# A change to a kernel

A Trainium2 kernel in Tile. Each change is traced through the code before it is run; then its result is given, and at the end why.

## The inputs

From the reference program:

~~~python
D_MODEL = 1024
BATCH = 1
SEQ = 256
DEPTH = 2
PLE_DIM = 256
MIX_WIDTH = D_MODEL
RET_HEAD_DIM = 128
RET_HEADS = (MIX_WIDTH // 2) // RET_HEAD_DIM
RET_WIDTH = RET_HEADS * RET_HEAD_DIM
MOBA_HEAD_DIM = 128
MOBA_HEADS = (MIX_WIDTH - RET_WIDTH) // MOBA_HEAD_DIM
MOBA_WIDTH = MOBA_HEADS * MOBA_HEAD_DIM
SPLIT_SIZES = [RET_WIDTH] * 4 + [MOBA_WIDTH] * 4
IN_WIDTH = sum(SPLIT_SIZES)
RET_CHUNK = 128
MOBA_BLOCK = 256
MOBA_TOPK = 3
MOBA_Q_CHUNK = 64
N_BUCKETS = 32
MAX_DISTANCE = 2048
ROPE_THETA = 10000.0
EPS = 1e-6
NEG_INF = -1e30
kernel_name = "hymba_retention_moba_hybrid"
_drawn_inputs = setup_inputs
def setup_inputs(seed: int = 0) -> dict:
    key = jax.random.key(seed)
    ks = jax.random.split(key, 12)
    f = jnp.float32
    nrm = jax.random.normal
    return {
        "x": nrm(ks[0], (BATCH, SEQ, D_MODEL), f),
        "p": nrm(ks[1], (DEPTH, BATCH, SEQ, PLE_DIM), f),
        "norm_g": 1.0 + 0.02 * nrm(ks[2], (DEPTH, D_MODEL), f),
        "w_in": nrm(ks[3], (DEPTH, D_MODEL, IN_WIDTH), f) * D_MODEL ** -0.5,
        "ret_norm_g": 1.0 + 0.02 * nrm(ks[4], (DEPTH, RET_WIDTH), f),
        "q_norm_g": 1.0 + 0.02 * nrm(ks[5], (DEPTH, MOBA_HEAD_DIM), f),
        "k_norm_g": 1.0 + 0.02 * nrm(ks[6], (DEPTH, MOBA_HEAD_DIM), f),
        "rel_bias": 0.5 * nrm(ks[7], (N_BUCKETS, MOBA_HEADS), f),
        "w_out": nrm(ks[8], (DEPTH, MIX_WIDTH, D_MODEL), f) * MIX_WIDTH ** -0.5,
        "w_ple": nrm(ks[9], (DEPTH, PLE_DIM, D_MODEL), f) * PLE_DIM ** -0.5,
        "ple_norm_g": 1.0 + 0.02 * nrm(ks[10], (DEPTH, D_MODEL), f),
        "w_ple_gate": nrm(ks[11], (DEPTH, D_MODEL, D_MODEL), f) * D_MODEL ** -0.5,
    }
def setup_inputs(seed=0):
    import zlib
    import numpy as np
    out = dict(_drawn_inputs(seed))
    spreads = {}
    factors = {'ret_norm_g': 5.927,
     'q_norm_g': 8.0,
     'k_norm_g': 8.0,
     'ple_norm_g': 4.621,
     'rel_bias': 5.015}
    for name, (base, spread) in spreads.items():
        noise = np.random.default_rng([zlib.crc32(name.encode()), seed]).standard_normal(out[name].shape)
        drawn = base * np.exp(spread * noise) if base else spread * noise
        out[name] = __import__('jax').numpy.asarray(drawn.astype(out[name].dtype))
    for name, factor in factors.items():
        out[name] = (out[name] * factor).astype(out[name].dtype)
    return out
~~~

## The kernel

This version passes the check below. Parts that the changes do not touch are left out, as marked.

~~~python
import collections
import math
from contextlib import ExitStack
import numpy as np
import concourse.bass as bass
import concourse.tile as tile
from concourse import mybir
from concourse._compat import with_exitstack
F32 = mybir.dt.float32
F32R = mybir.dt.float32r
U16 = mybir.dt.uint16
AF = mybir.ActivationFunctionType
ALU = mybir.AluOpType
AX = mybir.AxisListType
P = 128
D = 1024
S = 256
MT = S // P
KT = D // P
DEPTH = 2
H = 4
DH = 128
GW = 512
PLE = 256
N_BUCKETS = 32
MAX_DISTANCE = 2048
ROPE_THETA = 10000.0
EPS = 1e-6
NEG_INF = -1e30
RQ, RK, RV, RZ, MQ, MK, MV, MZ = range(8)
ORDER = (MQ, MK, RQ, RK, MZ, MV, RV, RZ)
WARM = 9
SPAN = 384
C_ROT = 0
C_DEC = MT * 2 * DH
C_END = C_DEC + H * 256
BLOCK = GW + S
Q_NG = 0
Q_RG = Q_NG + DEPTH * KT
Q_QG = Q_RG + DEPTH * H
Q_KG = Q_QG + DEPTH
Q_END = Q_KG + DEPTH
FIRST = 2 * S + Q_END
EARLY = {0: FIRST, "late": S, ("K", 0): GW, 1: BLOCK, ("K", 1): GW, **{k: BLOCK for k in range(2, KT)}}
PE, ACT, DVE, POOL, SP = range(5)
ROW = 0.227
LANES, LINE = 4, 4
TILE = 12 * ROW
HOP = 0.15
TURN = 0
AHEAD = 1.6
U_BUFS, W_BUFS, T_BUFS = 3, 2, 3
BUFS = dict(T=T_BUFS, V=1, G=1, PS=1)
S_BUFS, H_BUFS = 9, 5
LIFT = {}
class Chain:
    count = collections.Counter()
    def __init__(self, gen, key, at):
        self.gen, self.key, self.ready, self.done, self.on = gen, key, at, False, None
        self.name = gen.__name__, Chain.count[gen.__name__]
        Chain.count[gen.__name__] += 1
        self.next()
    def due(self):
        return (self.key() if callable(self.key) else self.key) + LIFT.get(self.name, 0.0)
    def next(self):
        try:
            self.want = next(self.gen)
        except StopIteration:
            self.want, self.done = None, True
class Mark:
    done, ready = False, 0.0
class Flow:
    def __init__(self, slots):
        self.clock = {PE: 0.0, ACT: 3.0, DVE: 1.0, POOL: 1.0, SP: 0.7}
        self.dma = 0.0
        self.live = []
        self.free_at = {k: [0.0] * n for k, n in slots.items()}
        self.lent, self.lending = [], False
        self.loaded, self.after_turn = 0.0, False
        self.end = 0.0
    def begin(self, gen, key, at=None):
        c = Chain(gen, key, self.clock[PE] + HOP if at is None else at)
        if not c.done:
            self.live.append(c)
        return c
    def reach(self, mark):
        mark.done, mark.ready = True, self.end
    def soon(self, slack):
        return self.clock[PE] + slack
    def can(self, c):
        eng, cost, take, after, mb = c.want
# ... lines 92 to 110 left out
    def backlog(self):
        return 9.0 if self.dma < 14 else 1.6 if self.dma < 60 else 0.7
    def pick(self):
        by = {}
# ... lines 115 to 119 left out
        for eng, cs in by.items():
# ... lines 121 to 125 left out
        start, eng, cs = best
        return start, min((c for r, c in cs if r <= start), key=Chain.due)
    def lay(self, start, c):
        eng, cost, take, after, mb = c.want
# ... lines 130 to 139 left out
        self.end = self.clock[eng] = start + cost
        c.ready, c.on = self.end, eng
# ... lines 142 to 155 left out
    def free(self, name, at=None):
        self.free_at[name].append(self.end if at is None else at)
    def lend(self, *names):
        t = self.end + 1e-6 * len(self.lent)
        for n in names:
            t = max(t, min(self.free_at[n]))
            self.free_at[n].remove(min(self.free_at[n]))
        self.back(names, t)
    def back(self, names, at):
        if names is None:
            self.free("w", at)
        elif self.lending:
            at += 1e-7
            self.free("w", at)
            self.lent.append((at, names))
        else:
            for n in names:
                self.free(n, at)
    def run(self):
        while (p := self.pick()) is not None and p[0] <= self.clock[PE]:
            self.lay(*p)
    def row(self, us):
        self.run()
        self.clock[PE] += us
    def force(self):
        p = self.pick()
        assert p is not None, [c.want for c in self.live]
        self.lay(*p)
    def need(self, c):
        while not c.done:
            self.force()
        self.clock[PE] = max(self.clock[PE], c.ready + HOP)
    def take(self, name):
        while not self.free_at[name]:
            self.force()
        t = min(self.free_at[name])
        self.free_at[name].remove(t)
        self.clock[PE] = max(self.clock[PE], t)
    def drain(self):
        while self.live:
            self.force()
def ask(eng, cost, take=(), after=(), mb=None):
    return eng, cost, take, after, mb
@with_exitstack
def tile_hybrid_trunk(ctx: ExitStack, tc: tile.TileContext, early, x, pT, ple_g, rel_bias,
                      w_in, w_out, w_ple, w_gate, consts, out):
    nc = tc.nc
    E_ = mybir.EngineType
    ctx.enter_context(tc.manual_schedule(engines={E_.PE, E_.SP, E_.Activation, E_.DVE, E_.Pool}))
    def pool(name, bufs, space=None):
        kw = {} if space is None else {"space": space}
        return ctx.enter_context(tc.tile_pool(name=name, bufs=bufs, **kw))
    Chain.count.clear()
    flow = Flow(dict(wst=S_BUFS, w=H_BUFS, tmp=4, tok=3, u16=U_BUFS, w16=W_BUFS, T=T_BUFS, PS=1, V=1, G=1, K2=1, Q2=1, acc=4, mix=4))
    cp = pool("cp", 1)
    cq = pool("cq", 1)
    wst_p = pool("wst", S_BUFS)
    wh_p = pool("wh", H_BUFS)
    wl_p = pool("wl", H_BUFS)
    cr = pool("cr", 1)
    act_p = pool("act", 2)
    cs = pool("cs", 1)
    ct = pool("ct", 1)
    xp = pool("xp", 1)
    big = pool("big", T_BUFS)
    tmp_p = pool("tmp", 4)
    tok_p = pool("tok", 3)
    sm = pool("sm", 4)
    acc_p = pool("acc", 4, bass.MemoryType.PSUM)
    mix_p = pool("mix", 4, bass.MemoryType.PSUM)
    dram = pool("dram", 1, bass.MemoryType.DRAM)
    def small(n, name):
        return sm.tile([P, n], F32, name=name)
    par = cp.tile([P, Q_END], F32, name="par")
    warm = small(1, "warm")
    nc.vector.memset(warm, 0.0)
    nc.scalar.activation(warm, warm, AF.Tanh)
    ones = nc.const_aps.tensor(1.0, (P, GW), mybir.dt.bfloat16)
    ps0 = mix_p.tile([P, GW], F32, name="mix")
    for i in range(WARM):
        nc.tensor.matmul(ps0, ones[:, :P], ones, start=True, stop=True)
    flow.clock[PE] = 4.3
    x_t = xp.tile([P, MT, D], F32, name="x_t")
    cst = cp.tile([P, C_END], F32, name="cst")
    neghalf = cq.tile([P, 8], F32, name="neghalf")
    nc.vector.memset(neghalf, -0.5)
    rb = cr.tile([H, N_BUCKETS], F32, name="rb")
    cq.tile([P, 16], F32, name="gap")
    cs.tile([P, 48], F32, name="gap")
    ct.tile([P, 48], F32, name="gap")
    nc.scalar.dma_start(rb, rel_bias)
    qkg = cq.tile([P, DEPTH], F32, name="qkg")
    rot = cst[:, C_ROT:C_DEC].rearrange("p (m t d) -> p m t d", m=MT, t=2)
    dec = cst[:, C_DEC:C_END].rearrange("p (h n) -> p h n", h=H)
    tbias = cp.tile([P, H, S], F32, name="tb")
    def load(dst, src, mb, after=()):
        def gen():
            yield ask(SP, 0.45, after=after, mb=mb)
            nc.sync.dma_start(dst(), src())
            yield ask(SP, 0.0)
        return gen()
    class Stage:
        all, skip = [], 0
        def __init__(self, src):
            self.names = [None, None]
            self.i = len(Stage.all)
            Stage.all.append(self)
            self.parts = [None, None]
            self.chains = [None, None]
            self.src = src
            self.lead = [9.3] * 2
            if src is not None:
                for c in range(self.skip, 2):
                    self.chains[c] = flow.begin(self.gen(c), lambda c=c: due(2 * self.i + c) - self.lead[c], 0.0)
        def gen(self, c):
            yield ask(SP, 0.42, take=("wst",), mb=0.5)
            s = wst_p.tile([P, 2, GW], F32, name="wst")
            nc.sync.dma_start(s, self.src[:, 2 * c:2 * c + 2])
            self.lead[c] = 9.6
            yield ask(ACT, 0.955, take=("w",))
            self.names[c] = names = flow.got
            if names == ("K2",):
                both = big.tile([P, 2, 2, GW], F32R, name="K2", bufs=1)
                hi, lo = both[:, 0], both[:, 1]
            else:
                hi, lo = (big.tile([P, 2, GW], F32R, name=n, bufs=BUFS[n]) for n in names) if names else (
                    wh_p.tile([P, 2, GW], F32R, name="wh"), wl_p.tile([P, 2, GW], F32R, name="wl"))
            nc.scalar.copy(hi, s)
            self.lead[c] = 5.7
            yield ask(DVE, 1.135)
# ... lines 286 to 288 left out
        def part(self, c):
            now[0] = max(now[0], 2 * self.i + c)
            flow.need(self.chains[c])
            return self.parts[c]
        def free(self, c):
            flow.back(self.names[c], flow.clock[PE])
    now = [0]
    def due(i):
        return flow.clock[PE] + (i - now[0]) * TILE
    class Parts:
        def __init__(self):
            self.both = act_p.tile([P, KT, 2, S], F32R, name="a")
            self.hi, self.lo = self.both[:, :, 0], self.both[:, :, 1]
            self.made = {}
        def of(self, m, k):
            return (v[:, k, m * P:(m + 1) * P] for v in (self.hi, self.lo))
        def need(self, m, k):
            if (m, k) in self.made:
                flow.need(self.made.pop((m, k)))
    def columns(w, sl):
        t0, t1 = sl.start // P, sl.stop // P
        return bass.AP(tensor=w.tensor, offset=w.offset + (LANES - 1 - t0) * LINE,
                       ap=[w.ap[0], [-LINE, t1 - t0], [LANES * LINE, P // LINE], [1, LINE]])
    def lanes(w):
        return columns(w, slice(0, GW))
    def line_half(w, c0):
        return bass.AP(tensor=w.tensor, offset=w.offset + c0 + (LANES - 1) * LINE,
                       ap=[w.ap[0], [-LINE, LANES], [LANES * LINE, S // LANES // LINE], [1, LINE]])
    def mm3(ps, a, m, k, stage, kk, start, stop, cols=slice(0, GW)):
        a.need(m, k)
        wh, wl = stage.part(kk // 2)[kk % 2]
        ah, al = a.of(m, k)
        flow.row(3 * ROW * (cols.stop - cols.start) / GW)
        wh, wl = (lanes(w) if cols.stop - cols.start == GW else line_half(w, cols.start) for w in (wh, wl))
        nc.tensor.matmul(ps, ah, wh, start=start, stop=False)
        nc.tensor.matmul(ps, ah, wl, start=False, stop=False)
        nc.tensor.matmul(ps, al, wh, start=False, stop=stop)
    def bank(pool, name):
        flow.take(name)
        return pool.tile([P, GW], F32, name=name)
    groups = []
    def tick():
        while groups:
            conds, fn, banks, margin = groups[0]
            cs = [c for f in conds for c in f()]
            if any(c is None for c in cs) or not all(c.done and c.ready + margin <= flow.clock[PE] for c in cs):
                return
            if sum(t + (0 if conds else margin) <= flow.clock[PE] for t in flow.free_at["mix"]) < banks:
                return
            groups.pop(0)
            fn()
    def force_groups():
        while groups:
            conds, fn, *_ = groups.pop(0)
            for f in conds:
                for c in f():
                    flow.need(c)
            fn()
    a0 = Parts()
    gains = {}
    def early_block(key):
        at = sum(EARLY[k] for k in list(EARLY)[:list(EARLY).index(key)])
        return early[:, at:at + EARLY[key]]
    def first_block(k, home, at):
        b = home[:, at:at + BLOCK]
        w = b[:, :GW] if k else home[:, at:at + 2 * FIRST].rearrange("p (t n) -> p t n", t=2)[:, :, :S].rearrange("p t (l n) -> p t l n", n=2 * LINE)
        src = b[:, GW:] if k else home[:, at + S:at + 2 * S]
        n = BLOCK if k else FIRST
        yield ask(SP, 0.43, mb=n / 2048)
        nc.sync.dma_start(home[:, at:at + n], early_block(k))
        yield ask(ACT, 0.62 if k else 0.36, take=() if k % 2 else ("w",))
        if k == 0:
            gains["g"] = home[:, at + 2 * S:at + FIRST]
            nc.gpsimd.tensor_copy(par, gains["g"])
        if k % 2 == 0:
            firsts["w"] = wh_p.tile([P, 2, GW], F32R, name="wh"), wl_p.tile([P, 2, GW], F32R, name="wl")
        hi, lo = firsts[k, "w"] = [v[:, k % 2] for v in firsts["w"]]
        if k:
            nc.scalar.copy(hi, w)
            firsts[k, "lo"] = flow.begin(first_low(k, w, hi, lo), k - 19.7, flow.end + HOP)
        else:
            firsts["split"] = [v.rearrange("p (l t n) -> p t l n", t=2, n=2 * LINE) for v in (hi, lo)]
            nc.scalar.copy(firsts["split"][0][:, 0], w[:, 0])
        g = gains["g"][:, Q_NG + k:Q_NG + k + 1]
        if k < 3:
            yield ask(DVE, 0.35)
            nc.vector.tensor_scalar(a0.hi[:, k], src, g, None, op0=ALU.mult)
        else:
            yield ask(ACT, 0.45)
            nc.scalar.activation(a0.hi[:, k], src, AF.Copy, scale=g)
        firsts[k, "a"] = flow.begin(first_input(k, src, g), k - (19.6 if k > 1 else 19.9), flow.end)
    def late_columns(home):
        w = home[:, :2 * FIRST].rearrange("p (t n) -> p t n", t=2)[:, :, :S]
        yield ask(SP, 0.43, mb=S / 2048)
        nc.sync.dma_start(w[:, 1], early_block("late"))
        w = w.rearrange("p t (l n) -> p t l n", n=2 * LINE)
        yield ask(ACT, 0.36)
        hi, lo = firsts["split"]
        nc.scalar.copy(hi[:, 1], w[:, 1])
        firsts[0, "lo"] = flow.begin(first_low(0, w, hi, lo), -19.7, flow.end + HOP)
    def key_block(k):
        yield ask(SP, 0.43, take=() if k else ("wst",), mb=0.25)
        if not k:
            firsts["K"] = wst_p.tile([P, 2, GW], F32, name="wst")
        src = firsts["K"][:, k]
        nc.sync.dma_start(src, early_block(("K", k)))
        yield ask(ACT, 0.62 if k else 0.36, take=() if k else ("w",))
        if not k:
            firsts["Kw"] = wh_p.tile([P, 2, GW], F32R, name="wh"), wl_p.tile([P, 2, GW], F32R, name="wl")
        hi, lo = firsts["K", k, "w"] = [v[:, k] for v in firsts["Kw"]]
        if k:
            nc.scalar.copy(hi, src)
            firsts["K", k, "lo"] = flow.begin(key_low(k, src, hi, lo), k - 19.3, flow.end + HOP)
        else:
            firsts["K", k, "half"] = flow.begin(key_half(src, hi, lo), -19.65, flow.end - 0.36)
            nc.scalar.copy(hi[:, :S], src[:, :S])
    def key_half(src, hi, lo):
        yield ask(DVE, 0.35)
        nc.vector.tensor_copy(hi[:, S:], src[:, S:])
        firsts["K", 0, "lo"] = flow.begin(key_low(0, src, hi, lo), -19.6, flow.end + HOP)
    def key_low(k, src, hi, lo):
        yield ask(DVE, 0.605)
        nc.vector.tensor_tensor(lo, src, hi.bitcast(F32), op=ALU.subtract)
        if k:
            flow.free("wst")
    def first_done(k):
        firsts["left", k] = firsts.get(("left", k), 2) - 1
        if k >= 4 and not firsts["left", k]:
            flow.free("wst")
    def first_low(k, w, hi, lo):
        yield ask(DVE, 0.605)
        nc.vector.tensor_tensor(lo, w, hi.bitcast(F32), op=ALU.subtract)
        first_done(k)
    def first_input(k, src, g):
        yield ask(DVE, 0.4)
        nc.vector.scalar_tensor_tensor(a0.lo[:, k], src, g, a0.hi[:, k].bitcast(F32),
                                       op0=ALU.mult, op1=ALU.subtract)
        first_done(k)
    firsts = {}
    class FirstStage(Stage):
        def __init__(self, src, skip):
            self.skip = skip
            super().__init__(src)
    def first_rows(k, ps, start, stop, key=()):
        now[0] = max(now[0], k // 2 + (k > 1))
        flow.need(firsts[key + (k,)])
        wh, wl = firsts[key + (k, "w")]
        if key + (k, "half") in firsts:
            flow.need(firsts[key + (k, "half")])
        rows = [(("lo", "hi"), wh, (k, "a")), (("hi", "lo"), wl, key + (k, "lo"))]
        order = [(("hi", "hi"), wh, None)] + (rows if k < 2 or key else rows[::-1])
        for i, (which, w, c) in enumerate(order):
            if c:
                flow.need(firsts[c])
            halves = k + i == 0 and not key
            for j, sl in enumerate([slice(S, GW), slice(0, S)] if halves else [slice(0, GW)]):
                if j:
                    flow.need(firsts["late"])
                for m in range(MT):
                    flow.row(0.12 if halves else ROW)
                    nc.tensor.matmul(ps[m][:, sl], (a0.lo if which[0] == "lo" else a0.hi)[:, k, m * P:(m + 1) * P],
                                     columns(w, sl), start=start and i + j == 0, stop=stop and i == 2)
    def first_blocks():
        home, at = act_p.tile([P, KT, 2, S], F32, name="a").rearrange("p k t s -> p (k t s)"), 0
        for k in range(KT):
            if k >= 4:
                flow.take("wst")
                home, at = wst_p.tile([P, 2, GW], F32, name="wst").rearrange("p k n -> p (k n)"), 0
            firsts[k,] = flow.begin(first_block(k, home, at), k - 20.0, 0.0)
            if k == 0:
                firsts["late"] = flow.begin(late_columns(home), -19.95, 0.0)
            if k < 2:
                firsts["K", k] = flow.begin(key_block(k), k - 19.5, 0.0)
            at += BLOCK if k else 2 * FIRST
    first_blocks()
    S_IN, S_OUT, S_PLE, S_GATE = {}, {}, {}, {}
    PF, PH, GB = {}, {}, {}
    for l in range(DEPTH):
        pairs_in = [(g, half) for g in ORDER for half in range(2)]
        if l:
            pairs_in[:4] = [(g, half) for half in range(2) for g in ORDER[:2]]
        for g, half in pairs_in:
            skip = l == 0 and {MQ: 2, MK: 1 - half}.get(g, 0)
            S_IN[l, g, half] = FirstStage(w_in[l, g, half], skip) if skip else Stage(w_in[l, g, half])
        for half in (1, 0):
            for n in range(2):
                S_OUT[l, n, half] = Stage(w_out[l, n, half])
        S_PLE[l] = Stage(w_ple[l])
        for n in range(2):
            for half in range(2):
                S_GATE[l, n, half] = Stage(w_gate[l, n, half])
    L_X = flow.begin(load(lambda: x_t, lambda: x, 1.0), 20.2, 0.0)
    bd = dram.tile([H, SPAN], F32, name="bd")
    bt = tbias.rearrange("p h s -> p (h s)")[:H, :SPAN]
    def bias():
        yield ask(POOL, 0.5)
        nc.gpsimd.memset(bt, NEG_INF)
        runs = [_bucket(i) for i in range(S)]
        exact = N_BUCKETS // 2
        nc.gpsimd.tensor_copy(bt[:, P - 1:P - 1 + exact], rb[:, :exact])
        for b in range(exact, max(runs) + 1):
            i, n = runs.index(b), runs.count(b)
            nc.gpsimd.tensor_copy(bt[:, P - 1 + i:P - 1 + i + n], rb[:, b:b + 1].to_broadcast([H, n]))
        yield ask(POOL, 2.5)
        yield ask(POOL, 1.0)
        nc.gpsimd.dma_start(bd, bt)
        yield ask(POOL, 2.0)
        yield ask(SP, 0.39, mb=1.2)
        shifts = bass.AP(tensor=bd.tensor, offset=bd.offset, ap=[[1, P], [SPAN, H], [1, S]])
        nc.sync.dma_start(tbias, shifts)
        yield ask(SP, 0.0)
    L_B = flow.begin(bias(), 44.7, 3.0)
    L_ROT = flow.begin(load(lambda: cst[:, :C_DEC], lambda: consts[:, :C_DEC], 0.25), 22.9, 0.0)
    L_DEC = flow.begin(load(lambda: cst[:, C_DEC:], lambda: consts[:, C_DEC:], 0.5), 75.0, 60.0)
    def halves(src, name):
        yield ask(ACT, 0.95, take=("u16",))
        u = tok_p.tile([P, 2, GW], U16, name="u16", bufs=U_BUFS)
        nc.scalar.copy(u, src.bitcast(U16).rearrange("p (n t) -> p t n", t=2))
        if name:
            flow.free(name)
        return u
    def turned(u, raw, take=()):
        yield ask(SP, 1.25, take=("w16",), mb=TURN)
        w = tok_p.tile([P, 2, 4, P], U16, name="w16", bufs=W_BUFS)
        nc.sync.dma_start(w.rearrange("p t h k -> p (t h) k"), u.rearrange("p t n -> p (t n)"),
                          transpose=True)
        dst = None
        for t in range(2):
            yield ask(DVE, 0.35, take=() if t else take)
            if not t:
                flow.free("u16")
                dst = raw()
            v = dst[:, t]
            nc.vector.tensor_copy(v, w[:, t].rearrange("p (h b) k -> p h (b k)", h=v.shape[1]))
        flow.free("w16")
    def to_parts(a, m, k0, u, g=None):
        box = []
        def raw():
            box.append(tmp_p.tile([P, GW], F32, name="tmp"))
            return box[0].bitcast(U16).rearrange("p (j k t) -> p t j k", j=4, t=2)
        yield from turned(u, raw, ("tmp",))
        src = box[0].rearrange("p (k t) -> p k t", k=4)
# ... lines 531 to 534 left out
        h = a.hi[:, k0:k0 + 4, m * P:(m + 1) * P]
        nc.scalar.copy(h, src)
        yield ask(DVE, 0.605)
        nc.vector.tensor_tensor(a.lo[:, k0:k0 + 4, m * P:(m + 1) * P], src, h.bitcast(F32), op=ALU.subtract)
        flow.free("tmp")
    def made(a, m, k0, c):
        for k in range(k0, k0 + 4):
            a.made[m, k] = c
        return c
    def rsqrt(dst, src, scale, us):
        n = src.shape[-1]
        t = small(8, "rs_t")
        yield ask(DVE, 0.1)
        nc.vector.tensor_scalar(t[:, :n], src, scale, EPS, op0=ALU.mult, op1=ALU.add)
        yield ask(POOL, us)
        nc.gpsimd.tensor_tensor(dst, t[:, :n], neghalf[:, :n], op=ALU.pow)
    def squares(srcs, t, bank=None):
        for j, s in enumerate(srcs):
            yield ask(ACT, 0.62, take=("tmp",))
            junk = tmp_p.tile([P, GW], F32, name="tmp")
            nc.scalar.activation(junk, s, AF.Square, accum_out=t[:, j:j + 1])
            flow.free("tmp")
    def summed(t):
        r = small(1, "ssq1")
        yield ask(DVE, 0.1)
        nc.vector.tensor_tensor(r, t[:, 0:1], t[:, 1:2], op=ALU.add)
        return r
    E, ST_X = {}, {}
    DONE = [[[Mark() for _ in range(2)] for _ in range(MT)] for _ in range(DEPTH)]
    def x_stats(l, m, after=()):
        t = small(2, "ssq")
        yield ask(ACT, 0.0, after=after)
        yield from squares([x_t[:, m, :GW], x_t[:, m, GW:]], t)
        ss = yield from summed(t)
        e = small(1, "epsx")
        yield ask(DVE, 0.1)
        nc.vector.tensor_scalar(e, ss, EPS / D, EPS * EPS, op0=ALU.mult, op1=ALU.add)
        ST_X[l, m, "e"] = e
        ST_X[l, m] = flow.begin(x_scale(l, m, ss), flow.soon(4 if l else 0.3), flow.end)
    def x_scale(l, m, ss):
        r, h, r2 = (small(1, n) for n in ("rstd", "hr", "rstd2"))
        yield from rsqrt(r, ss, 1.0 / D, 0.55)
        yield ask(DVE, 0.1)
        nc.vector.tensor_scalar(h, r, 0.5, None, op0=ALU.mult)
        yield ask(DVE, 0.1)
        nc.vector.tensor_tensor(r2, r, r, op=ALU.mult)
        ST_X[l, m, "v"] = r, h, r2
    def embed(l):
# ... lines 583 to 585 left out
        E[l] = xp.tile([P, MT, D], F32, name="E")
# ... lines 587 to 614 left out
    L_PF, L_GB = {}, {}
    def load_p(l):
        if not l:
            PF["all"] = cp.tile([P, DEPTH, 2, S], F32, name="pf")
            L_PF["all"] = flow.begin(load(lambda: PF["all"], lambda: pT, 0.5), flow.soon(20))
        PF[l], L_PF[l] = PF["all"][:, l], L_PF["all"]
        GB[l] = cp.tile([P, D], F32, name="gb")
        L_GB[l] = flow.begin(load(lambda: GB[l], lambda: ple_g[l][None, :].to_broadcast([P, D]), 0.5),
                             flow.soon(25))
        ph = cp.tile([P, 2, S], F32R, name="ph")
        pl = cp.tile([P, 2, S], F32R, name="pl")
        def split():
            yield ask(ACT, 0.53, after=(L_PF[l],))
            nc.scalar.copy(ph, PF[l])
            yield ask(DVE, 0.605)
            nc.vector.tensor_tensor(pl, PF[l], ph.bitcast(F32), op=ALU.subtract)
        PH[l] = ph, pl, flow.begin(split(), flow.soon(60))
    def layer(l, aT):
        last = l == DEPTH - 1
        T, TC, V, G, VC, GC = {}, {}, {}, {}, {}, {}
        K2, Q2 = {}, {}
        VA = {g: Mark() for g in (MV, RV)}
        def stats(m):
            return ST_X[l, m, "v"]
        def need_stats(m):
            return (ST_X[l, m],)
        def to_heads(name, m, u, scale=None):
            def raw():
                if name not in T:
                    T[name] = big.tile([P, H, S], F32, name="T")
                return T[name].bitcast(U16).rearrange("p h (k t) -> p t h k", t=2)[:, :, :, m * P:(m + 1) * P]
            yield from turned(u, raw, () if m else ("T",))
            t = slice(m * P, (m + 1) * P)
            src = T[name][:, :, t]
            TC[name, m].key += 13.9 if name in (MQ, MK) else 12.7
            if name == MQ and not m:
                yield ask(ACT, 0.64)
                nc.scalar.activation(src, src, AF.Copy, scale=scale)
            elif name in (MK, RQ):
                yield ask(ACT, 0.53, take=() if m else ("K2",))
                if not m:
                    K2[name] = big.tile([P, 2, H, S], F32R, name="K2", bufs=1)
                hi, lo = (K2[name][:, i, :, t] for i in range(2))
                nc.scalar.copy(hi, src)
                yield ask(DVE, 0.605)
                nc.vector.tensor_tensor(lo, src, hi.bitcast(F32), op=ALU.subtract)
            elif (name, m) in ((MQ, 1), (RK, 0)):
                yield ask(ACT, 0.64, take=("Q2",))
                both = cs.tile([P, 2, H, P], F32R, name="Q2")
                hi, lo = Q2[name] = both[:, 0], both[:, 1]
                if scale is None:
                    nc.scalar.copy(hi, src)
                else:
                    nc.scalar.activation(hi, src, AF.Copy, scale=scale)
                yield ask(DVE, 0.605)
                if scale is None:
                    nc.vector.tensor_tensor(lo, src, hi.bitcast(F32), op=ALU.subtract)
                else:
                    nc.vector.scalar_tensor_tensor(lo, src, scale, hi.bitcast(F32), op0=ALU.mult, op1=ALU.subtract)
        def qk_norm(g, m, ps):
            ss = small(H, "qss")
            yield ask(ACT, 0.255, take=("tmp",))
            junk = tmp_p.tile([P, GW], F32, name="tmp")
# ... lines 678 to 689 left out
            o = tok_p.tile([P, GW], F32, name="tok")
# ... lines 691 to 695 left out
        def rope(g, m, ps):
# ... lines 697 to 700 left out
            t = tmp_p.tile([P, GW], F32, name="tmp")
            o = tok_p.tile([P, GW], F32, name="tok")
# ... lines 703 to 713 left out
        def value(g, m, ps):
            yield ask(ACT, 0.585, take=() if m else ("V",), after=need_stats(m) + ((VA[g],) if m else ()))
            if not m:
                V[g] = big.tile([P, MT, GW], F32, name="V", bufs=1)
                flow.reach(VA[g])
            nc.scalar.activation(V[g][:, m], ps, AF.Copy, scale=stats(m)[0 if g == MV else 2])
            flow.free("acc")
        def gate(g, m, ps):
            yield ask(ACT, 0.59, take=("tmp",), after=need_stats(m))
            th = tmp_p.tile([P, GW], F32, name="tmp")
            nc.scalar.activation(th, ps, AF.Tanh, scale=stats(m)[1])
            yield ask(DVE, 0.605, take=() if m else ("G",))
            if not m:
                G[g] = big.tile([P, MT, GW], F32, name="G", bufs=1)
            nc.vector.scalar_tensor_tensor(G[g][:, m], th, 1.0, ps, op0=ALU.add, op1=ALU.mult)
            flow.free("acc")
            flow.free("tmp")
        def after_proj(g, m, ps):
            fn, slack = {MQ: (qk_norm, -1.0 if l else -5.8), MK: (qk_norm, -4.1 if l else 1.1), RQ: (rope, 8.2),
                         RK: (rope, 0), MZ: (gate, 2.6), MV: (value, 3.2), RV: (value, -4.2), RZ: (ret_gate, -6.2)}[g]
            c = flow.begin(fn(g, m, ps), flow.soon(slack))
            {MV: VC, RV: VC, MZ: GC, RZ: GC}.get(g, TC)[g, m] = c
            if g == RZ:
                YC[m, 0] = made(yT, m, 0, c)
        def project(gs, by_m=False, pre=None):
            ps = pre or {}
            for half in range(2):
# ... lines 741 to 755 left out
        def probs(m, h0, per, ps):
# ... lines 757 to 759 left out
            s = tok_p.tile([P, GW], F32, name="tok")
# ... lines 761 to 764 left out
            yield ask(DVE, 0.6)
            nc.vector.tensor_reduce(nm[:, :per], sv, axis=AX.X, op=ALU.max, negate=True)
            for j in range(per):
                yield ask(ACT, 0.39 if per == 4 else 0.5)
                nc.scalar.activation(sv[:, j], sv[:, j], AF.Exp, bias=nm[:, j:j + 1],
                                     accum_out=DEN[m][:, h0 + j:h0 + j + 1])
            u = yield from halves(s, "tok")
            raw = box["PT"].bitcast(U16).rearrange("p h (k t) -> p t h k", t=2)
            yield from turned(u, lambda: raw[:, :, h0:h0 + per, m * P:m * P + n])
        def three(ps, w, x):
            for i, (a, b) in enumerate(((0, 0), (0, 1), (1, 0))):
                nc.tensor.matmul(ps, w[a], x[b], start=i == 0, stop=i == 2)
        def moba_scores():
            q, k = T[MQ], T[MK]
            flow.take("PS")
            box["PT"] = big.tile([P, H, S + P], F32, name="PS", bufs=1)
            for m in range(MT):
                DEN[m] = small(H, "den")
            for m, h0, per in ((0, 0, 4), (1, 0, 2), (1, 2, 2)):
                n = (m + 1) * P
                ps = bank(mix_p, "mix")
                psv = ps.rearrange("p (h t) -> p h t", h=per)
                for h in range(h0, h0 + per):
                    if m:
                        flow.row(0.342)
                        three(psv[:, h - h0], [v[:, h] for v in Q2[MQ]], [K2[MK][:, i, h] for i in range(2)])
                    else:
                        flow.row(0.22)
                        nc.tensor.matmul(psv[:, h], q[:, h, :P], k[:, h, :P], start=True, stop=True)
                PC[m, h0] = flow.begin(probs(m, h0, per, ps), flow.soon(-1.4))
            for n in ("T", "T", "K2", "Q2"):
                flow.free(n, flow.clock[PE])
        def pv(m, lhs, v):
            ps = bank(mix_p, "mix")
            for h in range(H):
                for b in range(m + 1):
                    flow.row(0.22)
                    nc.tensor.matmul(ps[:, h * DH:(h + 1) * DH], lhs(h, m, b),
                                     v[:, b, h * DH:(h + 1) * DH], start=b == 0, stop=b == m)
            return ps
        yT, YC = Parts(), {}
        def moba_y(m, ps):
# ... lines 807 to 812 left out
            y = tok_p.tile([P, GW], F32, name="tok")
# ... lines 814 to 824 left out
        def moba_out():
            for m in range(MT):
                ps = pv(m, lambda h, m, b: box["PT"][:, h, (m + b) * P:(m + b + 1) * P], V[MV])
                YC[m, 4] = made(yT, m, 4, flow.begin(moba_y(m, ps), flow.soon(3.1)))
            flow.free("PS", flow.clock[PE])
            flow.free("V", flow.clock[PE])
            ret_scores_own()
        SC, RO, RC = {}, {}, {}
        def decayed(h0, n, cols, ps):
            yield ask(DVE, 0.605, after=(L_DEC,))
            nc.vector.tensor_tensor(box["ST"][:, h0:h0 + n, cols], ps.rearrange("p (h t) -> p h t", h=n),
                                    dec[:, h0:h0 + n, :GW // n], op=ALU.mult)
            flow.free("mix")
        def ret_scores_own():
            q, k = T[RQ], T[RK]
            flow.take("PS")
            box["ST"] = big.tile([P, H, S + P], F32, name="PS", bufs=1)
            ps = bank(mix_p, "mix")
            for h in range(H):
                flow.row(0.22)
                nc.tensor.matmul(ps[:, h * P:(h + 1) * P], k[:, h, P:], q[:, h, P:], start=True, stop=True)
            SC["own"] = flow.begin(decayed(0, H, slice(S, S + P), ps), flow.soon(4.9))
            for n in ("T", "T"):
                flow.free(n, flow.clock[PE])
        def ret_scores():
            for h0 in range(0, H, 2):
                ps = bank(mix_p, "mix")
                for h in range(h0, h0 + 2):
                    flow.row(0.342)
                    three(ps[:, (h - h0) * S:(h - h0 + 1) * S], [v[:, h] for v in Q2[RK]],
                          [K2[RQ][:, i, h] for i in range(2)])
                SC[h0] = flow.begin(decayed(h0, 2, slice(0, S), ps), flow.soon(4.2))
            for n in ("K2", "Q2"):
                flow.free(n, flow.clock[PE])
        def ret_norm(m, ps):
            st = sm.tile([P, H, 6], F32, name="bst")
            mv = sm.tile([P, H, 2], F32, name="bmv")
            for h in range(H):
# ... lines 863 to 874 left out
            for h in range(H):
                sl = slice(h * DH, (h + 1) * DH)
                yield ask(ACT, 0.19, take=() if m or h else ("T",))
                if "all" not in RO:
                    RO["all"] = big.tile([P, H, S], F32, name="T").rearrange("p h s -> p (h s)")
                o = RO["all"][:, m * GW:(m + 1) * GW]
                nc.scalar.activation(o[:, sl], ps[:, sl], AF.Identity, bias=mr[:, h:h + 1], scale=r2[:, h:h + 1])
            flow.free("mix")
            RO[m] = o
        def ret_out():
            for m in range(MT):
                ps = pv(m, lambda h, m, b: box["ST"][:, h, S:] if b else box["ST"][:, h, m * P:(m + 1) * P], V[RV])
                RC[m] = flow.begin(ret_norm(m, ps), flow.soon(9.6))
            flow.free("PS", flow.clock[PE])
            flow.free("V", flow.clock[PE])
            flow.lending = True
            flow.lend("T", "T")
            flow.lend("V", "PS")
            flow.lend("K2")
        def ret_tanh(m, ps, mark):
            yield ask(ACT, 0.59, take=("tmp",), after=need_stats(m))
            mark.tile = tmp_p.tile([P, GW], F32, name="tmp")
            nc.scalar.activation(mark.tile, ps, AF.Tanh, scale=stats(m)[1])
            flow.reach(mark)
        def ret_gate(g, m, ps):
# ... lines 900 to 904 left out
            y = tok_p.tile([P, GW], F32, name="tok")
# ... lines 906 to 914 left out
            yield from to_parts(yT, m, 0, u, par[:, Q_RG + l * H:Q_RG + (l + 1) * H])
        def both(d, *keys):
            return lambda: [d.get((g, m)) for g in keys for m in range(MT)]
        groups.append(([both(TC, MQ, MK), lambda: [L_B]], moba_scores, 3, 2.9))
# ... lines 919 to 957 left out
        SQ = [small(2, "sq") for _ in range(MT)]
        def added(m, n, ps):
            xs = x_t[:, m, n * GW:(n + 1) * GW]
            yield ask(DVE, 0.605)
            nc.vector.tensor_tensor(xs, ps, xs, op=ALU.add)
            flow.free("acc")
            u = yield from halves(xs, None)
            flow.begin(squared(m, n, xs), flow.soon(3 + 2 * m), flow.end)
            yield from to_parts(x1T, m, n * 4, u)
        def squared(m, n, xs):
            yield from squares([xs], SQ[m][:, n:n + 1])
            flow.reach(SQD[m][n])
        SQD = [[Mark() for _ in range(2)] for _ in range(MT)]
        HR = {}
        def hr1(m):
            s = small(1, "ssq1")
            yield ask(DVE, 0.15, after=SQD[m])
            nc.vector.tensor_tensor(s, SQ[m][:, 0:1], SQ[m][:, 1:2], op=ALU.add)
            r, h = small(1, "r1"), small(1, "hr1")
            yield from rsqrt(r, s, 1.0 / D, 0.55)
            yield ask(DVE, 0.1)
            nc.vector.tensor_scalar(h, r, 0.5, None, op0=ALU.mult)
            HR[m, "v"] = h
        for m in range(MT):
            for n in range(2):
                st = S_OUT[l, n, 0]
                for k in range(4):
                    mm3(acc[m][n], yT, m, k, st, k, False, k == 3)
                    if m and k % 2:
                        st.free(k // 2)
                made(x1T, m, n * 4, flow.begin(added(m, n, acc[m][n]), flow.soon(-5.8)))
            HR[m] = flow.begin(hr1(m), flow.soon(4))
        embed(l)
        if not last:
            aN = Parts()
        def gated(ps, m, c0, width, n):
            sl = slice(c0, c0 + width)
            f = width / GW
            yield ask(ACT, 0.06 + 0.5 * f, take=("tmp",), after=(HR[m],))
            th = tmp_p.tile([P, GW], F32, name="tmp")[:, :width]
            if last and n and width == GW:
                nc.scalar.activation(th.rearrange("p (s t n) -> p s t n", s=2, t=LANES),
                                     ps.rearrange("p (t s n) -> p s t n", s=2, t=LANES), AF.Tanh, scale=HR[m, "v"])
            else:
                nc.scalar.activation(th, ps, AF.Tanh, scale=HR[m, "v"])
            flow.free("acc")
            yield ask(DVE, 0.06 + 0.55 * f, after=(ST_X[l, m, "E"],))
            nc.vector.scalar_tensor_tensor(th, th, 1.0, E[l][:, m, sl], op0=ALU.add, op1=ALU.mult)
            yield ask(DVE, 0.06 + 0.55 * f)
            nc.vector.tensor_tensor(x_t[:, m, sl], x_t[:, m, sl], th, op=ALU.add)
            flow.free("tmp")
            flow.reach(DONE[l][m][n])
            if last and n:
                yield ask(SP, 0.35, mb=width / 2048)
                nc.sync.dma_start(out[m * P:(m + 1) * P, sl], x_t[:, m, sl])
            elif last and m:
                yield ask(SP, 0.35, after=(DONE[l][0][0],), mb=0.5)
                nc.sync.dma_start(out[:, sl].rearrange("(m p) n -> p m n", m=MT), x_t[:, :, sl])
            elif last:
                return
            else:
# ... lines 1019 to 1021 left out
        for n in range(2):
            for m in range(MT):
                width = GW // 2 if last and n and m else GW
                if n and m:
                    flow.lending = False
                for c0 in range(0, GW, width):
                    ps = bank(acc_p, "acc")
                    sl = slice(c0, c0 + width)
                    for k in range(KT):
                        mm3(ps[:, sl], x1T, m, k, S_GATE[l, n, k // 4], k % 4, k == 0, k == KT - 1, sl)
                        if m and k % 2 and c0 + width == GW:
                            S_GATE[l, n, k // 4].free(k % 4 // 2)
                    c = flow.begin(gated(ps[:, sl], m, n * GW + c0, width, n), flow.soon(-5 if last and n else -2.5 if n else -0.7))
                    if not last:
                        made(aN, m, n * 4, c)
        return None if last else aN
    aT = a0
    for l in range(DEPTH):
        aT = layer(l, aT)
    flow.drain()
def _constants():
    f = np.float32
    c = np.zeros((P, C_END), f)
    half = DH // 2
    inv = np.power(f(ROPE_THETA), -np.arange(half, dtype=f) / f(half)).astype(f)
    ang = (np.arange(S, dtype=f)[:, None] * inv[None, :]).astype(f)
    cos, sin = np.cos(ang).astype(f), np.sin(ang).astype(f)
    rot = np.stack([np.concatenate([cos, cos], 1), np.concatenate([-sin, sin], 1)], 1)
    c[:, C_ROT:C_DEC] = rot.reshape(MT, P, 2 * DH).transpose(1, 0, 2).reshape(P, -1)
    rel = np.arange(S)[None, :] - np.arange(P)[:, None]
    for h in range(H):
        lg = np.log1p(-2.0 ** (-5.0 - h))
        d = np.where(rel >= 0, np.exp(lg * np.maximum(rel, 0)), 0.0) * DH ** -0.5
        c[:, C_DEC + h * S:C_DEC + (h + 1) * S] = d
    return c
def _bucket(dist):
    exact = N_BUCKETS // 2
    if dist < exact:
        return dist
    return min(exact + int(math.log(dist / exact) / math.log(MAX_DISTANCE / exact) * (N_BUCKETS - exact)),
               N_BUCKETS - 1)
def kernel(**inputs):
    import concourse.bacc as bacc
    from concourse.bass_utils import run_bass_kernel_spmd as run
    a = {k: np.ascontiguousarray(v) for k, v in inputs.items()}
    x = a["x"][0]
    consts = _constants()
    def laned(w, runs=P // LINE):
        return w.reshape(*w.shape[:-1], -1, LANES, runs, LINE)[..., ::-1, :, :].swapaxes(-3, -2).reshape(w.shape)
    def rows(w, n, half, runs=P // LINE):
        L, K, N = w.shape
        t = laned(w, runs).reshape(L, half, K // P // half, P, N // n, n)
        return np.ascontiguousarray(t.transpose(0, 4, 1, 3, 2, 5))
    def cols(g):
        return g.reshape(-1, P).T
    w_in = rows(a["w_in"], GW, 2)
    xT = x.T.reshape(2, KT // 2, P, S)
    blocks = np.concatenate([w_in[0, MQ].transpose(0, 2, 1, 3), xT], 3).reshape(KT, P, BLOCK)
    gains = np.concatenate([cols(a["norm_g"]), cols(a["ret_norm_g"]), cols(a["q_norm_g"]),
                            cols(a["k_norm_g"])], 1)
    early = {k: blocks[k] for k in range(1, KT)}
    sides = blocks[0][:, :GW].reshape(P, -1, 2, 2 * LINE).transpose(0, 2, 1, 3).reshape(P, 2, S)
    early[0] = np.concatenate([sides[:, 0], blocks[0][:, GW:], gains], 1)
    early["late"] = sides[:, 1]
    early |= {("K", k): w_in[0, MK, 0][:, k] for k in range(2)}
    w_gate = rows(a["w_ple_gate"], GW, 2)
    w_gate[DEPTH - 1, 1] = rows(a["w_ple_gate"][DEPTH - 1:], GW, 2, P // LINE // 2)[0, 1]
    w_ple = laned(a["w_ple"]).reshape(DEPTH, 2, P, 2, GW).transpose(0, 2, 3, 1, 4).reshape(DEPTH, P, 4, GW)
    arrays = {
        "early": np.concatenate([early[k] for k in EARLY], 1),
        "x": x.reshape(MT, P, D).transpose(1, 0, 2),
        "pT": a["p"][:, 0].transpose(0, 2, 1).reshape(DEPTH, 2, P, S).transpose(2, 0, 1, 3),
        "ple_g": a["ple_norm_g"],
        "rel_bias": a["rel_bias"].T,
        "w_in": w_in,
        "w_out": rows(a["w_out"], GW, 2),
        "w_ple": w_ple,
        "w_gate": w_gate,
        "consts": consts,
    }
    nc = bacc.Bacc("TRN2", target_bir_lowering=False, num_devices=1, dynamic_dma_scratch_size=4096)
    maps, args = {}, []
    for name, v in arrays.items():
        v = np.ascontiguousarray(v)
        maps[f"in_{name}"] = v
        args.append(nc.dram_tensor(f"in_{name}", v.shape, mybir.dt.from_np(v.dtype), kind="ExternalInput").ap())
    args.append(nc.dram_tensor("out_0", (S, D), F32, kind="ExternalOutput").ap())
    with tile.TileContext(nc, schedule_with_timeline_sim=True) as tc:
        tile_hybrid_trunk(tc, *args)
    r = run(nc, [maps], core_ids=[0])
    return r.results[0]["out_0"].reshape(1, S, D)
~~~

## The check

Each version is built for the chip and then run in the instruction-level simulator with its race detector on. The run must end, and the outputs must be finite and agree with the reference within bounds. A version can fail by a data race, a semaphore race, a deadlock, NaN or inf, wrong values, a read of memory that it has not written, or a refusal by the build. The simulator fills memory that was never written with NaN and refuses most reads of bytes that still belong to an earlier tile. Tile gives a tile its slot at its first write; tiles of one tag take their slots in the order in which the code first writes them, while other ready work may be reordered; a deadlock over slots is found when the kernel is built.

## Change 1, to the kernel above

~~~diff
--- before.py
+++ after.py
@@ -501,17 +501,15 @@
     L_ROT = flow.begin(load(lambda: cst[:, :C_DEC], lambda: consts[:, :C_DEC], 0.25), 22.9, 0.0)
     L_DEC = flow.begin(load(lambda: cst[:, C_DEC:], lambda: consts[:, C_DEC:], 0.5), 75.0, 60.0)
     def halves(src, name):
-        yield ask(ACT, 0.95, take=("u16",))
-        u = tok_p.tile([P, 2, GW], U16, name="u16", bufs=U_BUFS)
-        nc.scalar.copy(u, src.bitcast(U16).rearrange("p (n t) -> p t n", t=2))
+        yield ask(ACT, 0.0, take=("u16",))
         if name:
             flow.free(name)
-        return u
+        return src.bitcast(U16).rearrange("p (n t) -> p t n", t=2)
     def turned(u, raw, take=()):
         yield ask(SP, 1.25, take=("w16",), mb=TURN)
         w = tok_p.tile([P, 2, 4, P], U16, name="w16", bufs=W_BUFS)
-        nc.sync.dma_start(w.rearrange("p t h k -> p (t h) k"), u.rearrange("p t n -> p (t n)"),
-                          transpose=True)
+        for t in range(2):
+            nc.sync.dma_start(w[:, t], u[:, t], transpose=True)
         dst = None
         for t in range(2):
             yield ask(DVE, 0.35, take=() if t else take)
~~~

### Trace

1. The diff, hunk by hunk (one hunk, two parts).
- `halves`: the ScalarE copy into the `u16` tile (pool `tok_p`, tag `u16`, `U_BUFS` = 3) is removed. The `ask` stays with cost 0.0 and `take=("u16",)`. `flow.free(name)` stays. The function now returns a view of `src`: `src.bitcast(U16).rearrange("p (n t) -> p t n", t=2)`.
- `turned`: one transposing DMA becomes two, `w[:, t]` from `u[:, t]`, on the SP queue, tag `w16`. No PSUM bank and no hand-written semaphore is touched.

2. The source pattern. `src` is [128, 512] fp32, a `tok` tile or a half row of `x_t`. As uint16 it is [128, 1024]. The rearrange gives [128, 2, 512], with step 1 on `t` and step 2 on `n`.
- t = 0: `u[:, 0]` names uint16 elements 0, 2, ..., 1022, so bytes 0, 4, ..., 2044.
- t = 1: `u[:, 1]` names elements 1, 3, ..., 1023, so bytes 2, 6, ..., 2046.
Before the change, `u.rearrange("p t n -> p (t n)")` was one contiguous run of 1024 elements (2048 bytes) per partition, because the ScalarE copy had separated low and high halves. Now the innermost contiguous run is 2 bytes.

3. Is this operand legal for a crossbar transpose? The Trainium skill, "DMA: Bandwidth & Descriptors", lists these constraints: HWDGE only, SBUF destination, 2-byte dtype, partition count a multiple of 16, 32-byte SBUF alignment.
- `nc.sync`, the SBUF tile `w`, uint16 and 128 partitions meet the first four.
- The t = 1 source starts 2 bytes past the start of `src`, which is not a multiple of 32. The table does not say which SBUF side the alignment binds, and here both sides are SBUF.
- The same page describes the crossbar as working on 256-byte tiles and source rows, and says a strided last dim lowers to one descriptor per element. A step-2 source has no 256-byte row; its longest run is one element.
Both points go against the new operand, and both are visible statically in the access pattern.

4. The destination. `w` is [128, 2, 4, 128] uint16. `w[:, 0]` covers bytes 0 to 1023 and `w[:, 1]` bytes 1024 to 2047, both 32-byte aligned relative to the tile, and disjoint. Source column j·128 + r of half t goes to partition r, block j, as `(t h)` placed it before. Should the DMA be accepted, each `tensor_copy(v, w[:, t]...)` reads a half that its own DMA wrote in full, with the earlier values.

5. Descriptor count, should the source lower per element. Each DMA moves 128 × 512 = 65,536 elements. Over 16 engines that is 4,096 plus one each, under the 65,535 limit that the same page gives for SP. A hang from that limit does not follow. Both DMAs come from SP, one transpose stream, so no second stream is introduced.

6. The `u16` bookkeeping. `halves` takes `u16` once, and `turned` returns it once at `if not t: flow.free("u16")`. The count of 3 stays balanced with no tile behind it, so the Python planner is not starved by that name.

7. The early free. `flow.free("tok")` in `probs` now runs before the DMA that reads `s` is issued. Previously the ScalarE copy was the last reader and preceded the free. Can a `tok` slot be rewritten too early? The tiles come from `tok_p` with 3 slots, and Tile holds a slot until all readers finish, so the data is not overwritten. The risk is order instead, as `manual_schedule` fixes each engine's sequence. With tiles A, B, C live and A freed early, a fourth tile D may be written on DVE before A's DMA is issued. If A's chain still waits for one of the 2 `w16` slots, that slot is released by `tensor_copy` on DVE. Where those copies stand behind D's write, D waits on A's DMA, the DMA waits on `w16`, and `w16` waits on D. Whether that order arises depends on `can`, `pick` and `lay`, which are left out.

8. The moved read of `x_t`. In `added`, `halves(xs, None)` now lets the DMA read `xs` directly, after `tensor_tensor(xs, ps, xs)` wrote it. The later writer is `tensor_tensor(x_t[:, m, sl], x_t[:, m, sl], th)` in `gated`. It follows `mm3` on `x1T` for all k of the same m, and `x1T` is built from those DMAs through `to_parts`. The read therefore completes before that write.

9. Weighing. The step-2 source, and the 2-byte offset at t = 1, are present at the first call of `turned` on every schedule, and are met as the instruction is built. The slot cycle of step 7 is only possible, and would be found later, at scheduling. Steps 4, 5, 6 and 8 close. The forecast is a refusal by the build of `dma_start(w[:, t], u[:, t], transpose=True)`, with a deadlock over `tok` and `w16` second.

Verdict before the run: the build refuses it (chance of passing: 7 in 100).

### Result

The version deadlocked.

~~~text
DeadlockException: Deadlock detected!
Tile tok_715 (needed by I-716, InstTensorTensor from kernel.py::760) is waiting for a slot of tag 'tok' (without tag= or offset=, a tile's tag is its name) of pool 'tok' (bufs=3); all of that tag's slots are held by tok_648, tok_663, tok_702.
Tile w16_754 (needed by I-755, InstDmaTransposeAnt from kernel.py::512) is waiting for a slot of tag 'w16' (without tag= or offset=, a tile's tag is its name) of pool 'tok' (bufs=2); all of that tag's slots are held by w16_650, w16_705.
If the tiles on a line above must be live at the same time, raise bufs= for their tag or give some of them another tag.
  line 1107, in kernel: with tile.TileContext(nc, schedule_with_timeline_sim=True) as tc:
~~~

## Why change 1 failed

Another version passed the same check. Against the failing version (the hunks that bear on the fault; 13 others are left out):

~~~diff
--- before.py
+++ after.py
@@ -501,15 +496,17 @@
     L_ROT = flow.begin(load(lambda: cst[:, :C_DEC], lambda: consts[:, :C_DEC], 0.25), 22.9, 0.0)
     L_DEC = flow.begin(load(lambda: cst[:, C_DEC:], lambda: consts[:, C_DEC:], 0.5), 75.0, 60.0)
     def halves(src, name):
-        yield ask(ACT, 0.0, take=("u16",))
+        yield ask(ACT, 0.95, take=("u16",))
+        u = tok_p.tile([P, 2, GW], U16, name="u16", bufs=U_BUFS)
+        nc.scalar.copy(u, src.bitcast(U16).rearrange("p (n t) -> p t n", t=2))
         if name:
             flow.free(name)
-        return src.bitcast(U16).rearrange("p (n t) -> p t n", t=2)
+        return u
     def turned(u, raw, take=()):
         yield ask(SP, 1.25, take=("w16",), mb=TURN)
         w = tok_p.tile([P, 2, 4, P], U16, name="w16", bufs=W_BUFS)
-        for t in range(2):
-            nc.sync.dma_start(w[:, t], u[:, t], transpose=True)
+        nc.sync.dma_start(w.rearrange("p t h k -> p (t h) k"), u.rearrange("p t n -> p (t n)"),
+                          transpose=True)
         dst = None
         for t in range(2):
             yield ask(DVE, 0.35, take=() if t else take)
~~~

The message reports a cycle over slots, found at build. The rule comes from the code: `manual_schedule` fixes each engine's order to the one `Flow` traces, which is sure to be free of slot cycles only if `flow.free(name)` follows the tile's last reader.

After the change, the last readers of a `tok` tile are the two `dma_start(w[:, t], u[:, t], transpose=True)` in `turned`, yet `halves` still frees `tok` before them. The planner then admits `tok_715` while tok_648, tok_663 and tok_702 hold all 3 slots.

I-716 (in `probs`, likely VectorE) waits for a slot. A holder likely waits for I-755 to read it. I-755 needs a `w16` slot, and w16_650 and w16_705 hold both. Those are released by the `tensor_copy(v, w[:, t]...)` on VectorE, likely queued behind I-716. The Trainium skill, "PSUM — Partial Sum Buffer", states that VectorE's queue is strict FIFO.

The same `flow.free(name)` stands in the passing kernel, where `nc.scalar.copy(u, src...)` was the last reader of `src` and was traced before the free. The passing version restores that copy into the `u16` tile, so the free again follows the last reader, and it has no step-2 transpose source. It differs in 13 other hunks too, but the first kernel, which differs from the failing version in the lines of change 1 alone, also passes.

The build stopped here, so nothing was run.

On a chip. The build stops while the instructions are being ordered, so no program exists and nothing reaches a chip.

The trace in hindsight. Step 7 described this cycle: "D waits on A's DMA, the DMA waits on `w16`, and `w16` waits on D". Step 9 ranked it second and claimed that the step-2 source and the 2-byte offset "are met as the instruction is built". That was assumed. Step 3 had conceded that the table "does not say which SBUF side the alignment binds", and no printed line refuses the operand. The message names I-755 as InstDmaTransposeAnt, so the call was accepted when traced; later stages and the chip are not run.

The printed code favoured step 7. The free follows an `ask` of cost 0.0, and the reader must still take one of 2 `w16` slots. `moba_scores` starts three `probs` chains in a row against 3 `tok` slots, and `qk_norm` and `rope` use the same tag. The exact order rests on `pick` and `lay`, which are left out. The numbers of steps 2, 4 and 5 recount correctly.

To carry over. When a change removes a staging copy in a kernel whose engine order is fixed by its own slot planner, find the tile's new last reader and check that the planner's free still follows it. If it does not, and that reader waits for another scarce tag, rank the slot cycle above a refusal that no printed line or skill page settles.
